# A change to a kernel

A Trainium2 kernel in Tile for eight cores. Each change is traced through the code before it is run; then its result is given, and at the end why.

## The inputs

From the reference program:

~~~python
D_MODEL = 1024
BATCH = 1
SEQ = 512
DEPTH = 2
GRID_W = 64
CTX_LEN = 256
HEAD_DIM = 64
N_GROUPS = 4
GROUP_W = D_MODEL // N_GROUPS
A_HEADS = GROUP_W // HEAD_DIM
A_KV_HEADS = A_HEADS // 2
A_WINDOW = 128
BLK = 128
CONV_CH = GROUP_W
CONV_K = 31
C_HEADS = GROUP_W // HEAD_DIM
C_QK_DIM = HEAD_DIM // 2
C_V_DIM = HEAD_DIM
D_HEADS = GROUP_W // HEAD_DIM
NA_KH = 8
NA_KW = 16
FFN_HIDDEN = -(-8 * D_MODEL // (3 * 256)) * 256
PROJ_SIZES = (A_HEADS * HEAD_DIM, A_KV_HEADS * HEAD_DIM, A_KV_HEADS * HEAD_DIM,
              2 * CONV_CH,
              C_HEADS * 2 * C_QK_DIM, C_HEADS * 2 * C_QK_DIM, C_HEADS * C_V_DIM,
              D_HEADS * HEAD_DIM, D_HEADS * HEAD_DIM, D_HEADS * HEAD_DIM)
IN_WIDTH = sum(PROJ_SIZES)
SPLIT_IDX = tuple(int(v) for v in np.cumsum(PROJ_SIZES)[:-1])
MIX_WIDTH = A_HEADS * HEAD_DIM + CONV_CH + C_HEADS * C_V_DIM + D_HEADS * HEAD_DIM
ROPE_BASE = 10000.0
EPS = 1e-6
NEG_INF = -1e30
_drawn_inputs = setup_float32
def setup_float32(seed: int = 0) -> dict:
    key = jax.random.key(0)
    ks = jax.random.split(key, 25)
    nrm = lambda k, shape, s: jax.random.normal(k, shape, jnp.float32) * s
    D, F = D_MODEL, FFN_HIDDEN
    return {
        'x': nrm(ks[0], (BATCH, SEQ, D), 1.0),
        'c': nrm(ks[1], (BATCH, D), 1.0),
        'ctx': nrm(ks[2], (BATCH, CTX_LEN, D), 1.0),
        'c_ctx': nrm(ks[3], (D,), 1.0),
        'norm1_g': 1.0 + nrm(ks[4], (DEPTH, D), 0.1),
        'norm2_g': 1.0 + nrm(ks[5], (DEPTH, D), 0.1),
        'w_ada': nrm(ks[6], (DEPTH, D, 6 * D), 0.5 * D ** -0.5),
        'b_ada': nrm(ks[7], (DEPTH, 6 * D), 0.02),
        'w_in': nrm(ks[8], (DEPTH, D, IN_WIDTH), D ** -0.5),
        'w_out': nrm(ks[9], (DEPTH, MIX_WIDTH, D), MIX_WIDTH ** -0.5),
        'attn_sink': nrm(ks[10], (DEPTH, A_HEADS), 1.0),
        'conv_w': nrm(ks[11], (DEPTH, CONV_K, 1, CONV_CH), CONV_K ** -0.5),
        'conv_b': nrm(ks[12], (DEPTH, CONV_CH), 0.02),
        'conv_ln_g': 1.0 + nrm(ks[13], (DEPTH, CONV_CH), 0.1),
        'conv_ln_b': nrm(ks[14], (DEPTH, CONV_CH), 0.02),
        'diff_lq1': nrm(ks[15], (DEPTH, C_QK_DIM), 0.1),
        'diff_lk1': nrm(ks[16], (DEPTH, C_QK_DIM), 0.1),
        'diff_lq2': nrm(ks[17], (DEPTH, C_QK_DIM), 0.1),
        'diff_lk2': nrm(ks[18], (DEPTH, C_QK_DIM), 0.1),
        'diff_subln_g': 1.0 + nrm(ks[19], (DEPTH, C_V_DIM), 0.1),
        'na_rpb': nrm(ks[20], (DEPTH, D_HEADS, 2 * NA_KH - 1, 2 * NA_KW - 1), 0.1),
        'w_gate': nrm(ks[21], (DEPTH, D, F), D ** -0.5),
        'w_up': nrm(ks[22], (DEPTH, D, F), D ** -0.5),
        'w_down': nrm(ks[23], (DEPTH, F, D), F ** -0.5),
        'final_g': 1.0 + nrm(ks[24], (D,), 0.1),
    }
def setup_float32(seed=0):
    import zlib
    import numpy as np
    out = dict(_drawn_inputs(seed))
    spreads = {}
    factors = {'norm1_g': 2.672,
     'attn_sink': 64.0,
     'conv_b': 8.0,
     'conv_ln_g': 3.744,
     'conv_ln_b': 8.0,
     'diff_lq1': 8.0,
     'diff_lk1': 8.0,
     'diff_lq2': 8.0,
     'diff_lk2': 7.139,
     'diff_subln_g': 3.607,
     'na_rpb': 8.0}
    for name, (base, spread) in spreads.items():
        noise = np.random.default_rng([zlib.crc32(name.encode()), seed]).standard_normal(out[name].shape)
        drawn = base * np.exp(spread * noise) if base else spread * noise
        out[name] = __import__('jax').numpy.asarray(drawn.astype(out[name].dtype))
    for name, factor in factors.items():
        out[name] = (out[name] * factor).astype(out[name].dtype)
    return out
def setup_inputs():
    return {k: jnp.asarray(v).astype(jnp.bfloat16) for k, v in setup_float32(0).items()}
~~~

## The kernel

This version passes the check below. Parts that the changes do not touch are left out, as marked.

~~~python
import math
from contextlib import ExitStack
import ml_dtypes
import numpy as np
import concourse.bass as bass
from concourse import mybir
BF = mybir.dt.bfloat16
F32 = mybir.dt.float32
AF = mybir.ActivationFunctionType
ALU = mybir.AluOpType
AX = mybir.AxisListType
ALLC = ("core_a", "core_b", "hbm")
# ... lines 13 to 32 left out
def _consts():
# ... lines 34 to 68 left out
    addc = np.concatenate([add1.reshape(2, 128, 896), add2.reshape(2, 128, 896)], axis=2)
# ... lines 70 to 86 left out
def kernel(tc, ins, outs):
    nc = tc.nc
    V, A, T, G, SP = nc.vector, nc.scalar, nc.tensor, nc.gpsimd, nc.sync
    C = {k: nc.inline_tensor(v, name=f"tab_{k}") for k, v in _consts().items()}
    with ExitStack() as es:
        P = es.enter_context(tc.sbuf_pool(name="persist", bufs=1))
        W = es.enter_context(tc.sbuf_pool(name="work", bufs=2))
        PB = es.enter_context(tc.psum_pool(name="psb", bufs=3))
        PQ = es.enter_context(tc.psum_pool(name="pss", bufs=2))
        def big(name, dt=F32, n=1024):
            return PB.tile([128, n], dt, name=name, tag="big")
        def small(name, dt=F32, n=512):
            return PQ.tile([128, n], dt, name=name, tag="small")
        def mm(out, lhsT, rhs, start, stop):
            T.matmul(out, lhsT=lhsT, rhs=rhs, start=start, stop=stop)
# ... lines 102 to 106 left out
        def run(*gens):
            for g in gens:
                for _ in g:
                    pass
        rows = P.tile([128, 128], BF, name="rows")
# ... lines 112 to 124 left out
        A.dma_start(out=rows[0:8, :], in_=ins["c"].rearrange("o (k p) -> (o k) p", p=128))
        A.dma_start(out=rows[8:16, :], in_=ins["c_ctx"].rearrange("(k p) -> k p", p=128))
# ... lines 127 to 131 left out
            t = P.tile([128, 8, 768], BF, name=f"wada{l}", tag="wada")
# ... lines 133 to 138 left out
        wada0, _ = load_ada(0)
        load_x(SP, 1)
        off = dict(c=0, cc=8, n1=16, n2=32, fg=48, cb=56, lg=60, lb=64)
        G.dma_start(out=rows[16:32, :], in_=ins["norm1_g"].rearrange("l (k p) -> (l k) p", p=128))
        G.dma_start(out=brow[:], in_=ins["b_ada"].rearrange("l (k p) -> (l k) p", p=128))
        G.dma_start(out=rpb[:], in_=ins["na_rpb"].rearrange("l o r c -> l (o r c)").partition_broadcast(64))
        def load_rows():
            G.dma_start(out=rows[32:48, :], in_=ins["norm2_g"].rearrange("l (k p) -> (l k) p", p=128))
            G.dma_start(out=rows[48:56, :], in_=ins["final_g"].rearrange("(k p) -> k p", p=128))
            for nm, ap in (("cb", ins["conv_b"]), ("lg", ins["conv_ln_g"]), ("lb", ins["conv_ln_b"])):
                G.dma_start(out=rows[off[nm] : off[nm] + 4, :], in_=ap.rearrange("l (k p) -> (l k) p", p=128))
        for q, nm in enumerate(("diff_lq1", "diff_lk1", "diff_lq2", "diff_lk2")):
            G.dma_start(out=lqk[:, q, :], in_=ins[nm].rearrange("l f -> (l f)").partition_broadcast(128))
        def load_small():
            for l in range(2):
                G.dma_start(out=cw31[:, 32 * l : 32 * l + 32], in_=ins["conv_w"][l, :, 0, :])
            G.dma_start(out=sink[:], in_=ins["attn_sink"].rearrange("l o -> (l o)").partition_broadcast(128))
            for l in range(2):
                G.dma_start(out=subg[64:128, l : l + 1], in_=ins["diff_subln_g"][l].rearrange("(p o) -> p o", o=1))
# ... lines 158 to 183 left out
        def load_wo(l):
            src = ins["w_out"][l]
            wo[l] = P.tile([128, 10, 1024], BF, name=f"wo_{l}", tag="wo")
            return [
                SP.dma_start(out=wo[l][:, 8:10, :], in_=src[256:512].rearrange("(t p) f -> p t f", p=128)),
                SP.dma_start(out=wo[l][0:64, 4:8, :], in_=src[768:1024].rearrange("(t p) f -> p t f", p=64)),
                SP.dma_start(out=wo[l][0:64, 0:4, :], in_=src[0:256].rearrange("(t p) f -> p t f", p=64)),
                SP.dma_start(out=wo[l][64:128, 0:4, :], in_=src[512:768].rearrange("(t p) f -> p t f", p=64)),
            ]
        def load_ffn(l):
            wg[l] = P.tile([128, 8, 352], BF, name=f"wg_{l}", tag="wg")
            wu[l] = P.tile([128, 8, 352], BF, name=f"wu_{l}", tag="wu")
            wd[l] = P.tile([128, 3, 1024], BF, name=f"wd_{l}", tag="wd")
            return [
                SP.dma_start(out=wg[l][:], in_=ins["w_gate"][l].rearrange("(k p) f -> p k f", p=128)),
                SP.dma_start(out=wu[l][:], in_=ins["w_up"][l].rearrange("(k p) f -> p k f", p=128)),
                SP.dma_start(out=wd[l][:, 0:2, :], in_=ins["w_down"][l, 0:256].rearrange("(t p) f -> p t f", p=128)),
                SP.dma_start(out=wd[l][0:96, 2, :], in_=ins["w_down"][l, 256:352]),
            ]
        rope = P.tile([128, 2048], BF, name="rope")
        addc = P.tile([128, 2, 14, 64], BF, name="addc")
# ... lines 205 to 211 left out
        def load_addc():
            SP.dma_start(
                out=addc[:].rearrange("p a b c -> p (a b c)"),
                in_=C["addc"][bass.ds(b, 1)].rearrange("o p f -> (o p) f"),
# ... lines 216 to 220 left out
        ident = misc[:, 0:128]
# ... lines 222 to 236 left out
        G.memset(zeros[:], 0.0)
# ... lines 238 to 243 left out
        A.preload_act_table_set("natural_log_exp_and_others")
        warm = small("warm")
        for _ in range(20):
            mm(warm[:, 0:128], ones_d[:], ones_d[:], True, True)
        def spin(ps, n):
            for _ in range(n):
                mm(ps[:, 0:448], ones_d[:], misc[:, 0:448], True, True)
# ... lines 251 to 256 left out
        G.memset(KA[64:65, :], 1.0)
        G.memset(KC[32:33, :], 1.0)
# ... lines 259 to 264 left out
        def rsqrt(out, in_, scale=1.0):
            p0, n = in_.start_partition(), in_.shape[0]
            A.activation(out, in_, AF.Ln, bias=epsc[p0 : p0 + n, :], scale=scale)
            A.activation(out, out, AF.Exp, scale=-0.5)
        def sigmoid(out, in_):
            p0, n = in_.start_partition(), in_.shape[0]
            q0, m = out.start_partition(), out.shape[0]
            A.activation(out, in_, AF.Relu, bias=limc[p0 : p0 + n, :])
            A.activation(out, out, AF.Exp, scale=-1.0, bias=limc[q0 : q0 + m, :])
            A.activation(out, out, AF.Ln, bias=1.0)
            A.activation(out, out, AF.Exp, scale=-1.0)
# ... lines 276 to 285 left out
        vec = P.tile([128, 68], F32, name="vec")
        pv0 = small("pv0", BF, 1024)
        T.transpose(pv0[:, 0:16], rows[0:16, :], ident[0:16, 0:16])
        V.tensor_copy(vec[:, 0:16], pv0[:, 0:16])
        vcol = lambda nm, i, n=8: vec[:, off[nm] + i : off[nm] + i + n]
        scv = P.tile([128, 8, 2], BF, name="scv")
        e1 = W.tile([128, 16], F32, name="e1", bufs=1)
        mods = [P.tile([128, 48, 2], F32, name=f"mods{l}") for l in range(2)]
        gains = [P.tile([128, 2, 8, 2], F32, name=f"gains{l}") for l in range(2)]
        bada = P.tile([128, 2, 48], F32, name="bada")
        def ada(l, q, wt):
            pm = small(f"pm{l}{q}")
            j0, n = 2 * q, 2 + 2 * q
            for j in range(n):
                for k in range(8):
                    o = 128 * (j0 + j)
                    mm(pm[:, 2 * j : 2 * j + 2], wt[:, k, o : o + 128], scv[:, k, :], k == 0, k == 7)
            ms = W.tile([128, 8], F32, name="ms")
            done = A.copy(ms[:, 0 : 2 * n], pm[:, 0 : 2 * n])
            send(f"mr{l}{q}", mr[l][q][:], ms[:, 0 : 2 * n], repeat="R p f -> S p R f")
            return done
        def ada_finish(l, q):
            a, z = ((0, 16), (16, 48))[q]
            V.tensor_tensor(
                mods[l][:, a:z, :], mr[l][q][:].rearrange("p r (j s) -> p (r j) s", s=2),
                bada[:, l, a:z].unsqueeze(2).to_broadcast([128, z - a, 2]), ALU.add,
            )
            V.scalar_tensor_tensor(
                gains[l][:, q], mods[l][:, 24 * q + 8 : 24 * q + 16, :], 1.0,
                vcol(("n1", "n2")[q], 8 * l).unsqueeze(2).to_broadcast([128, 8, 2]), ALU.add, ALU.mult,
# ... lines 316 to 319 left out
        def square(c, t, act):
            o = ssq[:, 2 * c + t : 2 * c + t + 1]
            junk = W.tile([128, 1024], BF, name="junka" if act else "junkv", tag="t2k", bufs=3)
            if act:
                A.activation(junk[:], xr[c][:, t, :], AF.Square, accum_out=o)
            else:
                V.scalar_tensor_tensor(junk[:], xr[c][:, t, :], 1.0, xr[c][:, t, :], ALU.mult, ALU.mult, accum_out=o)
        def rnorm(c):
            rsqrt(rr6[:, 2 * c : 2 * c + 2], ssq[:, 2 * c : 2 * c + 2], scale=1.0 / 1024)
        def diags(c, eng):
            dg = W.tile([128, 2, 2, 128], BF, name="dg")
            for t in range(2):
                r = rr6[:, 2 * c + t : 2 * c + t + 1]
                eng.tensor_scalar(dg[:, t, 0, :], ident, r, None, op0=ALU.mult)
                if eng is V:
                    V.scalar_tensor_tensor(dg[:, t, 1, :], ident, r, dg[:, t, 0, :], ALU.mult, ALU.subtract)
                else:
                    df = W.tile([128, 128], F32, name="df", tag="t1k", bufs=8)
                    eng.tensor_scalar(df[:], ident, r, None, op0=ALU.mult)
                    eng.tensor_tensor(dg[:, t, 1, :], df[:], dg[:, t, 0, :], ALU.subtract)
            return dg
        def xpose(c, dg):
            out = []
            for n, a in ((4, 0), (2, 4), (2, 6)) if c == 1 else ((4, 0), (4, 4)):
                ps = (small if n == 2 else big)(f"px{c}{a}")
                for k in range(n):
                    for t in range(2):
                        for hl in range(2):
                            o = 256 * k + 128 * t
                            f = 128 * (a + k)
                            mm(ps[:, o : o + 128], xr[c][:, t, f : f + 128], dg[:, t, hl, :], hl == 0, hl == 1)
                out += [ps[:, 256 * k : 256 * k + 256] for k in range(n)]
            return out
        def modulate0(c, px, eng):
            s = int(c == 2)
            for k in range(4) if eng is V else range(4, 8):
                g, m = gains[0][:, 0, k, s : s + 1], mods[0][:, k, s : s + 1]
                if eng is A:
                    A.activation(H0[c][:, k, :], px[k], AF.Identity, bias=m, scale=g)
                else:
                    V.tensor_scalar(H0[c][:, k, :], px[k], g, m, op0=ALU.mult, op1=ALU.add)
# ... lines 361 to 363 left out
        e_tab = [[None, None], [None, None]]
# ... lines 365 to 367 left out
        def bias_rows():
            for l in range(2):
                src = rpb[:, l, :]
                rev = bass.AP(src.tensor, src.offset + 464, [list(src.ap[0]), [-1, 465]])
                for w, ap in ((0, rev), (1, src)):
                    A.mul(brep[:, 48 + 465 * (2 * l + w) : 513 + 465 * (2 * l + w)], ap, colc[0:64, 1:2])
                yield
        def bias_write():
            SP.dma_start(out=bscr[:], in_=brep[:])
        def bias_read(l):
            for w in range(2):
                e_tab[l][w] = P.tile([128, 14, 64], BF, name=f"e{l}_{w}", tag=f"e{w}")
                for pb in range(2):
                    o = 48 + 465 * (2 * l + w) + 31 * (1 - pb) + 15
                    base = bscr[:]
                    SP.dma_start(
                        out=e_tab[l][w][64 * pb : 64 * pb + 64],
                        in_=bass.AP(base.tensor, base.offset + o, [[PITCH - 1, 64], [31, 14], [1, 64]]),
                    )
        def bias_add(l):
            for w in range(2):
                V.tensor_tensor(e_tab[l][w][:], e_tab[l][w][:], addc[:, w], ALU.add)
        nsink = P.tile([128, 2], F32, name="nsink")
        psink = P.tile([128, 2], F32, name="psink")
        coef = P.tile([128, 2], F32, name="coef")
        sg = P.tile([128, 2], F32, name="sg")
        diag = [P.tile([128, 8, 128], BF, name=f"diag{l}") for l in range(2)]
        def scalars():
            G.tensor_scalar(psink[:], sink[:], colc[:, 0:1], colc[:, 2:3], op0=ALU.mult, op1=ALU.subtract)
            G.tensor_scalar(nsink[:], psink[:], -1.0, None, op0=ALU.mult)
            pr = W.tile([128, 2, 2, 32], F32, name="lqkp", bufs=1)
            lv = lqk[:].rearrange("p q (l f) -> p q l f", l=2)
            G.tensor_tensor(pr[:, 0], lv[:, 0], lv[:, 1], ALU.mult)
            G.tensor_tensor(pr[:, 1], lv[:, 2], lv[:, 3], ALU.mult)
            yield
            sm = W.tile([128, 2, 2], F32, name="lsum", bufs=1)
            V.tensor_reduce(sm[:], pr[:], axis=AX.X, op=ALU.add)
            A.activation(sm[:], sm[:], AF.Exp)
            for l in range(2):
                li = 0.8 - 0.6 * math.exp(-0.3 * l)
                G.tensor_tensor(coef[:, l : l + 1], sm[:, 1, l : l + 1], sm[:, 0, l : l + 1], ALU.subtract)
                G.tensor_scalar(coef[:, l : l + 1], coef[:, l : l + 1], -li, colc[:, 1:2], op0=ALU.add, op1=ALU.mult)
                G.tensor_scalar(coef[:, l : l + 1], coef[:, l : l + 1], colc[:, 0:1], None, op0=ALU.add)
                G.tensor_scalar(sg[64:128, l : l + 1], subg[64:128, l : l + 1], 1.0 - li, None, op0=ALU.mult)
            yield
        def conv_diag(l):
            wr = W.tile([31, 128], BF, name="wr")
            G.tensor_tensor(
                wr[:].rearrange("p (j c) -> p j c", j=4), tapm[0:31].rearrange("p (j c) -> p j c", j=4),
                cw31[:, 32 * l : 32 * l + 32].unsqueeze(1).to_broadcast([31, 4, 32]), ALU.mult,
            )
            pw = small(f"pcw{l}")
            mm(pw[:, 0:8], wr[:], tapg[0:31], True, True)
            cwt = W.tile([128, 8], BF, name="cwt")
            A.copy(cwt[:], pw[:, 0:8])
            G.tensor_tensor(
                diag[l][:], cmask.unsqueeze(1).to_broadcast([128, 8, 128]),
                cwt[:].unsqueeze(2).to_broadcast([128, 8, 128]), ALU.mult,
            )
        xT = P.tile([128, 8, 96], F32, name="xT")
        def own_tokens():
            px = small("pxo", BF, 1024)
            pxv = px[:, 0:768].rearrange("p (k t) -> p k t", k=8)
            for k in range(8):
                T.transpose(pxv[:, k, :], xin[:, 128 * k : 128 * k + 128], ident[0:96, 0:96])
            V.tensor_copy(xT[:], pxv)
        def strm(c):
            return int(c == 2)
        def norm_stats(cols):
# ... lines 437 to 439 left out
            pm = small("pnorm")
            for q in range(2):
                A.activation(sq[:, 4 * q : 4 * q + 4, 0:n], xT[:, 4 * q : 4 * q + 4, a:z], AF.Square)
                for k in range(4 * q, 4 * q + 4):
                    mm(pm[:, 0:n], ones_d[:], sq[:, k, 0:n], k == 0, k == 7)
            r = W.tile([128, 96], F32, name="rn")
            rsqrt(r[:, 0:n], pm[:, 0:n])
# ... lines 447 to 451 left out
        def norm_gather(l, n, chunks, dsts, keys):
# ... lines 453 to 455 left out
            for i, c in enumerate(chunks):
# ... lines 457 to 459 left out
                V.tensor_tensor(hs[:], xgs[i][:], mods[l][:, 24 * n : 24 * n + 8, s : s + 1].to_broadcast([128, 8, 32]), ALU.add)
                send(keys[i], dsts[i][:].rearrange("p k (r t) -> p k r t", r=8), hs[:], repeat="R p k t -> S p k R t")
        def fold(ap, nch):
            if len(ap.shape) == 2:
                return ap[:, 0 : 256 * nch].rearrange("p (c s t) -> p c s t", s=8, t=32)
            return ap.rearrange("p s (c t) -> p c s t", t=32)
        def proj(w, c, H, name):
            ps = small(name)
            for k in range(8):
                mm(ps[:, 0:256], w[:, k, :], H[:, k, :], k == 0, k == 7)
            return ps
        def proj_c(l, c, H, st):
            s = slice(256 * c, 256 * c + 256)
            ps = (big if l == 0 and c == 0 else small)(f"p2{c}")
            for k in range(8):
                mm(ps[:, 0:256], w2[l][:, k, :], H[:, k, :], k == 0, k == 7)
# ... lines 476 to 478 left out
            A.copy(raw2[:, s], ps[:, 0:256])
            yield
            if c < 2:
                mm(ps[0:64, 256:512], perm2[0:64, :], raw2[0:64, s], True, True)
# ... lines 483 to 486 left out
                G.tensor_tensor(KC[0:32, s], ta[32:64], tb[32:64], ALU.add)
                V.tensor_tensor(QC[0:32, s], ta[0:32], tb[0:32], ALU.add)
# ... lines 489 to 492 left out
            yield
# ... lines 494 to 497 left out
        def glu_out(nch, st):
            ge, raw2 = st["ge"], st["raw2"]
            G.tensor_tensor(rep0[0:32, 15:527], ge[64:96, 0:512], raw2[64:96, 0:512], ALU.mult)
            if nch == 3:
                G.tensor_tensor(rep0[0:32, 559:815], ge[64:96, 512:768], raw2[64:96, 512:768], ALU.mult)
        def proj_a(l, c, H, st):
            s = slice(256 * c, 256 * c + 256)
            ps = proj(w1[l], c, H, f"p1{c}")
            if c < 2:
                raw1 = W.tile([128, 256], BF, name="raw1")
                A.copy(raw1[:], ps[:, 0:256])
                yield
                mm(ps[:, 256:512], perm1, raw1[:], True, True)
                ta1 = W.tile([128, 256], F32, name="ta1", tag="t1k", bufs=8)
                tb1 = W.tile([128, 256], F32, name="tb1", tag="t1k", bufs=8)
                V.tensor_tensor(ta1[:], ps[:, 0:256], rope[:, 256 * c : 256 * c + 256], ALU.mult)
                V.tensor_tensor(tb1[:], ps[:, 256:512], rope[:, 512 + 256 * c : 768 + 256 * c], ALU.mult)
                G.tensor_tensor(KA[0:64, s], ta1[0:64], tb1[0:64], ALU.add)
                V.tensor_tensor(QA[0:64, s], ta1[64:128], tb1[64:128], ALU.add)
            else:
                A.copy(KA[0:64, s], ps[0:64, 0:256])
                if l == 0:
                    A.mul(QA[0:64, s], ps[64:128, 0:256], 0.125)
            yield
        def proj_v(l, c, H):
            ps = small(f"pv{c}")
            for t in range(2):
                for k in range(8):
                    mm(ps[:, 128 * t : 128 * t + 128], H[:, k, 128 * t : 128 * t + 128], wv[l][:, k, :], k == 0, k == 7)
            pvw = ps[:, 0:256].rearrange("p (t w f) -> p t w f", t=2, w=2)
            A.copy(VA[:, 2 * c : 2 * c + 2, 0:64], pvw[:, :, 0, :])
            A.mul(VC[:, 2 * c : 2 * c + 2, 64:128], pvw[:, :, 1, :], coef[:, l : l + 1])
        def conv_rep(l, q_ctx):
            n = 828 if q_ctx else 540
            px = big("px")
            for j in range(4):
                mm(px[32 * j : 32 * j + 32, 0:512], ident[0:32, 0:32], rep0[0:32, j : j + 512], True, True)
                mm(px[32 * j : 32 * j + 32, 512:n], ident[0:32, 0:32], rep0[0:32, 512 + j : n + j], True, True)
            A.copy(rep[:, 0:n], px[:, 0:n])
        def conv_out(l, q_ctx, nch):
            cs = W.tile([128, 8, 32 * nch], BF, name=f"cs{l}", tag="t15", bufs=7)
            for i, (a, n) in enumerate(((0, 512), (544, 256)) if q_ctx else ((0, 512),)):
                pc = small("pc")
                for g in range(8):
                    mm(pc[:, 0:n], diag[l][:, g, :], rep[:, a + 4 * g : a + 4 * g + n], g == 0, g == 7)
                V.tensor_copy(fold(cs[:], nch)[:, 2 * i : 2 * i + n // 256], pc[:, 0:n].rearrange("p (c s t) -> p c s t", s=8, t=32))
                yield
            send(f"cr{l}", cr[l][:], cs[:], rearrange="R p S f -> S p R f")
            yield
        def conv_norm(l, nt, st):
            pcv = small("pcv")
            for ct in range(2):
                for r in range(4):
                    mm(pcv[:, nt * ct : nt * ct + nt], ident, cr[l][:, 4 * ct + r, :], r == 0, r == 3)
            cx = W.tile([128, 2, nt], BF, name=f"cx{l}", bufs=1, tag="cx")
            for ct in range(2):
                V.tensor_scalar(cx[:, ct, :], pcv[:, nt * ct : nt * ct + nt], vcol("cb", 2 * l + ct, 1), None, op0=ALU.add)
            yield
            pmu = small("pmu")
            for ct in range(2):
                mm(pmu[:, 0:nt], ones_c[:], cx[:, ct, :], ct == 0, ct == 1)
            cd = W.tile([128, 2, nt], F32, name=f"cd{l}", bufs=1, tag="cd")
            V.tensor_tensor(cd[:], cx[:], pmu[:, 0:nt].unsqueeze(1).to_broadcast([128, 2, nt]), ALU.subtract)
            csq = W.tile([128, 2, nt], BF, name=f"csq{l}", bufs=1, tag="csq")
            A.activation(csq[:], cd[:], AF.Square)
            yield
            pvr = small("pvr")
            for ct in range(2):
                mm(pvr[:, 0:nt], ones_c[:], csq[:, ct, :], ct == 0, ct == 1)
            rr = W.tile([128, nt], F32, name=f"rr{l}", bufs=1, tag="rr")
            rsqrt(rr[:], pvr[:, 0:nt])
            V.tensor_tensor(cd[:], cd[:], rr[:].unsqueeze(1).to_broadcast([128, 2, nt]), ALU.mult)
            for ct in range(2):
                V.tensor_scalar(
                    cd[:, ct, :], cd[:, ct, :], vcol("lg", 2 * l + ct, 1), vcol("lb", 2 * l + ct, 1), op0=ALU.mult, op1=ALU.add
                )
            ce = W.tile([128, 2, nt], F32, name=f"ce{l}", bufs=1, tag="ce")
            sigmoid(ce[:], cd[:])
            yc = W.tile([128, 2, nt], BF, name=f"yc{l}", bufs=1, tag="yc")
            V.tensor_tensor(yc[:], cd[:], ce[:], ALU.mult)
            st["yc"] = yc
            yield
        KQ = ((KA, QA, 64), (KC, QC, 32))
        def att_max(l, which, q_ctx, st):
            K, Q, d = KQ[which]
            nmx = W.tile([128, 6], F32, name=f"nmx{which}")
            st[which] = nmx
            for t in range(4):
                ps = big("s")
                q = Q[:, 128 * t : 128 * t + 128]
                mm(ps[:, 0:512], q, K[:, 0:512], True, which == 1)
                if which == 0:
                    mm(ps[:, 0:512].rearrange("p (a f) -> p a f", a=8), ident, e_tab[l][1][:, 6 - 2 * t : 14 - 2 * t, :], False, True)
                mm(ps[:, 512:768], q, K[:, 512:768], True, True)
                V.tensor_reduce(nmx[:, t : t + 1], ps[:, 0:768], axis=AX.X, op=ALU.max, negate=True)
                yield
            if q_ctx:
                ps = small("sc")
                for t in range(2):
                    mm(ps[:, 256 * t : 256 * t + 256], Q[:, 512 + 128 * t : 640 + 128 * t], K[:, 512:768], True, True)
                V.tensor_reduce(nmx[:, 4:6], ps[:].rearrange("p (a f) -> p a f", a=2), axis=AX.X, op=ALU.max, negate=True)
            yield
        def att_aug(l, which, q_ctx, st):
            K, Q, d = KQ[which]
            nq, w = 6 if q_ctx else 4, 2 - which
            nmx = st[which]
            nmb = W.tile([128, 6, w], BF, name=f"nmb{which}")
            if which == 0:
                V.tensor_scalar(nmb[:, 0:nq, 0], nmx[:, 0:nq], nsink[:, l : l + 1], None, op0=ALU.min)
                A.activation(nmb[:, 0:nq, 1], nmb[:, 0:nq, 0], AF.Exp, bias=psink[:, l : l + 1])
            else:
                V.tensor_copy(nmb[:, 0:nq, 0], nmx[:, 0:nq])
            yield
            pt = small("mt", BF, 1024)
            for t in range(nq):
                T.transpose(pt[d : d + w, 128 * t : 128 * t + 128], nmb[:, t, :], ident)
            st["aug", which] = A.copy(Q[d : d + w, 0 : 128 * nq], pt[d : d + w, 0 : 128 * nq])
            yield
        def att_exp(l, which, q_ctx, st):
            K, Q, d = KQ[which]
            if "PT" not in st:
                st["PT"] = P.tile([128, 2, 6, 512], BF, name=f"PT{l}", tag="wada")
            PT = st["PT"][:, which]
            for kp in range(3):
                ps = big("st")
                for u in range(2):
                    kt = 2 * kp + u
                    o = ps[:, 512 * u : 512 * u + 512]
                    bias = which == 0 and kt < 4
                    mm(o, K[:, 128 * kt : 128 * kt + 128], Q[:, 0:512], True, not bias)
                    if bias:
                        mm(o.rearrange("p (a f) -> p a f", a=8), ident, e_tab[l][0][:, 6 - 2 * kt : 14 - 2 * kt, :], False, True)
                A.activation(PT[:, 2 * kp : 2 * kp + 2, :].rearrange("p a f -> p (a f)"), ps[:], AF.Exp)
                yield
# ... lines 632 to 641 stand in the diff
            PT = st["PT"][:, which]
            Vt = (VA, VC)[which]
            nch = 3 if q_ctx else 2
            n = 256 * nch
            po = big("po")
            for kt in range(6):
                mm(po[:, 0:512], Vt[:, kt, :], PT[:, kt, :], kt == 0, which == 1 and kt == 5)
            if which == 1:
                yield
            PTc = st["P", which][1]
            if which == 0:
                mm(po[:, 0:512], selrow[64:66, :], QA[64:66, 0:512], False, True)
            if q_ctx:
                for u in range(2):
                    mm(po[:, 512:768], Vt[:, 4 + u, :], PTc[:, u, :], u == 0, which == 1 and u == 1)
                if which == 0:
                    mm(po[:, 512:768], selrow[64:66, :], QA[64:66, 512:768], False, True)
            yield
            o, d = (0, 64) if which == 0 else (64, 0)
            rd = W.tile([128, 768], F32, name="rd", tag="rd", bufs=1)
            A.activation(rd[o : o + 64, 0:n], po[d : d + 64, 0:n], AF.Ln)
            A.activation(rd[o : o + 64, 0:n], rd[o : o + 64, 0:n], AF.Exp, scale=-1.0)
            out = fold(ys[o : o + 64], nch)
            num, den = fold(po[o : o + 64], nch), fold(rd[o : o + 64], nch)
            V.tensor_tensor(out, num, den, ALU.mult)
            yield
        def subln(l, nt):
            yp = yr[l][:].rearrange("p (q u) f -> p q u f", u=2)
            oc = W.tile([128, 4, nt], F32, name=f"oc{l}", tag="t15", bufs=7)
            V.tensor_tensor(oc[64:128], yp[64:128, :, 0, :], yp[64:128, :, 1, :], ALU.add)
            oq = W.tile([128, 4, nt], BF, name=f"oq{l}", bufs=1, tag="oq")
            V.tensor_tensor(oq[64:128], oc[64:128], oc[64:128], ALU.mult)
            yield
            pn = small("pn")
            mm(pn[64:128, 0 : 4 * nt], ones_h[64:128, :], oq[64:128].rearrange("p a f -> p (a f)"), True, True)
            rh = W.tile([128, 4 * nt], F32, name=f"rh{l}", tag="t15", bufs=7)
            rsqrt(rh[64:128, :], pn[64:128, 0 : 4 * nt])
            V.scalar_tensor_tensor(
                yp[64:128, :, 0, :], oc[64:128], sg[64:128, l : l + 1],
                rh[64:128, :].rearrange("p (a f) -> p a f", a=4), ALU.mult, ALU.mult,
            )
# ... lines 683 to 689 stand in the diff
            def part(m, ts):
                o = 512 * (m // 4) + nt * (m % 4)
                for t in ts:
                    kk = 64 if 4 <= t < 8 else 128
                    rhs = yc[:, t - 8, :] if t >= 8 else yr[l][0:kk, 2 * (t - 4) + 1, :] if t >= 4 else yr[l][:, 2 * t, :]
                    mm(pw[:, o : o + nt], wo[l][0:kk, t, 128 * m : 128 * m + 128], rhs, False, t == 3 and m % 4 == 3)
            for m in range(8):
                part(m, (8, 9))
            for hf in range(2):
                for m in range(4 * hf, 4 * hf + 4):
                    part(m, (4, 5, 6, 7, 0, 1, 2, 3))
                pv4 = pw[:, 512 * hf : 512 * hf + 4 * nt].rearrange("p (m t) -> p m t", t=nt)
                tmp = W.tile([128, 4, 96], F32, name="rtmp", tag="t15", bufs=7)
                for a, z, s in [(0, 64, 0)] + ([(64, 96, 1)] if nt > 64 else []):
                    V.tensor_tensor(
                        tmp[:, :, a:z], pv4[:, :, a:z],
                        mods[l][:, g0 + 4 * hf : g0 + 4 * hf + 4, s : s + 1].to_broadcast([128, 4, z - a]), ALU.mult,
                    )
                xs = xT[:, 4 * hf : 4 * hf + 4, 0:nt]
                V.tensor_tensor(xs, xs, tmp[:, :, 0:nt], ALU.add)
        def mixer_send(l, H, st):
            q_ctx = l == 0
            nch = 3 if q_ctx else 2
            nt = 32 * nch
            if l:
                G.memset(QC[32:33, :], 0.0)
                G.memset(QA[64:66, :], 0.0)
                for c in range(2):
                    gc, ga = proj_c(l, c, H[c], st), proj_a(l, c, H[c], st)
                    next(gc), next(ga), next(gc), next(ga)
                    proj_v(l, c, H[c])
                run(proj_c(l, 2, H[2], st))
            mc = att_max(l, 1, q_ctx, st)
            next(mc)
            next(mc)
# ... lines 725 to 752 stand in the diff
                A.copy(vec[:, 32:68], pv2[:, 32:68])
# ... lines 754 to 789 stand in the diff
        def gate_up(l, H, wait=0):
            hT = W.tile([128, 3, 256], BF, name="hT", tag="t15", bufs=7)
            pg = big("pg")
            pu = small("pu")
            spin(pg, wait)
            for j, w in ((0, wg[l]), (1, wu[l])):
                for t in range(2):
                    for k in range(8):
                        o = 512 * j + 256 * t
                        mm(pg[:, o : o + 256], w[:, k, 128 * t : 128 * t + 128], H[:, k, :], k == 0, k == 7)
            for j, w in ((0, wg[l]), (1, wu[l])):
                for k in range(8):
                    mm(pu[0:96, 256 * j : 256 * j + 256], w[:, k, 256:352], H[:, k, :], k == 0, k == 7)
# ... lines 803 to 810 left out
        def down(l, c, hT):
            snd = W.tile([128, 8, 8, 32], BF, name="snd", tag="snd")
            for q in range(2):
                ps = big("dn")
                for m in range(4 * q, 4 * q + 4):
                    for t in range(3):
                        kk = 128 if t < 2 else 96
                        o = 256 * (m % 4)
                        mm(ps[:, o : o + 256], wd[l][0:kk, t, 128 * m : 128 * m + 128], hT[0:kk, t, :], t == 0, t == 2)
                f = V.tensor_copy if q == 0 else A.copy
# ... lines 821 to 826 left out
        def collect(l, c):
            pa = small("pa")
            for r in range(8):
                mm(pa[:, 0:256], ident, rcv[l][c][:, r].rearrange("p m t -> p (m t)"), r == 0, r == 7)
# ... lines 831 to 837 left out
            V.tensor_tensor(xs, xs, tmp[:], ALU.add)
        bias_pad()
        square(0, 1, False)
        square(0, 0, True)
        sigmoid(e1[:], vec[:, 0:16])
        rnorm(0)
        G.tensor_tensor(
            scv[:].rearrange("p k s -> p s k"), e1[:].rearrange("p (s k) -> p s k", s=2),
            vec[:, 0:16].rearrange("p (s k) -> p s k", s=2), ALU.mult,
        )
        sent = ada(0, 0, wada0)
        load_core()
        G.tensor_copy(colc[:], core[:, 128:132])
# ... lines 851 to 859 left out
        pv1 = small("pv1", BF, 1024)
        T.transpose(pv1[:, 0:32], rows[0:32, :], ident[0:32, 0:32])
        T.transpose(pv1[:, 128:224], brow[:], ident[0:96, 0:96])
        dg = diags(0, V)
        px0 = xpose(0, dg)
        V.tensor_copy(vec[:, 16:32], pv1[:, 16:32])
        V.tensor_copy(bada[:].rearrange("p a b -> p (a b)"), pv1[:, 128:224])
# ... lines 867 to 889 stand in the diff
        st0 = {}
        c0 = proj_c(0, 0, H0[0], st0)
        next(c0)
        rnorm(2)
        run(scal)
# ... lines 895 to 900 stand in the diff
        next(a0)
        px2 = xpose(2, dg)
        next(c1)
        modulate0(2, px2, V)
        modulate0(2, px2, A)
        a1 = proj_a(0, 1, H0[1], st0)
        next(a1)
        proj_v(0, 0, H0[0])
        next(a1)
        c2 = proj_c(0, 2, H0[2], st0)
        next(c2)
        next(c2)
        glu(st0, 0, 512)
        mixer_send(0, H0, st0)
        bias_read(1)
        conv_diag(1)
        cmA.__exit__(None, None, None)
        H2 = [[P.tile([128, 8, 256], BF, name=f"H2_{l}{c}", tag=f"r{3 * l + c}") for c in range(3 - l)] for l in range(2)]
        rcv = [[P.tile([128, 8, 8, 32], BF, name=f"rcv{l}{c}", tag=f"r{5 + 3 * l + c}") for c in range(3 - l)] for l in range(2)]
        H1 = [P.tile([128, 8, 256], BF, name=f"H1_{c}", tag=f"r{10 + c}") for c in range(3)]
        names = ["mr10", "mr11", "cr1", "yc1", "ya1"]
        names += [f"h2{l}{c}" for l in range(2) for c in range(3 - l)]
        names += [f"d{l}{c}" for l in range(2) for c in range(3 - l)] + [f"h1{c}" for c in range(3)]
        cmB = tc.collective(
            replica_groups=GROUPS, sems=len(names),
            shared_outs=[mr[1][0][:], mr[1][1][:], cr[1][:], yr[1][:]] + [t[:] for t in H2[0] + H2[1] + rcv[0] + rcv[1] + H1],
# ... lines 927 to 929 left out
        mixer_finish(0, st0)
# ... lines 931 to 939 left out
        load_wo(1)
# ... lines 941 to 944 left out
        ada(1, 0, wada1)
        collect(0, 0)
        down(0, 2, own[2])
        ada(1, 1, wada1)
# ... lines 949 to 952 left out
        bias_add(1)
# ... lines 954 to 956 left out
        load_ffn(1)
# ... lines 958 to 965 left out
        with tc.collective(replica_groups=GROUPS, sems=2, shared_outs=[og[:]], stream="out") as co:
            for c in range(2):
# ... lines 968 to 972 left out
                pf = small("pf", BF, 1024)
                for k in range(8):
                    T.transpose(pf[0:32, 128 * k : 128 * k + 128], xf[:, k, :], ident)
                of = W.tile([64, 1024], BF, name="of", tag="t2k", bufs=3)
                o = slice(32 * c, 32 * c + 32)
                V.tensor_copy(of[o, :], pf[0:32, :])
                inc = co.remote_dma_broadcast_einops(og[o], of[o], remote_sem=co.sems[c], repeat="R p f -> S p R f")
                co.wait_inc(co.sems[c], inc, acquire=[og[o]])
# ... lines 981 to 984 left out
~~~

## The check

Each version is built for the chip and then run in the instruction-level simulator with its race detector on. The run must end, and the outputs must be finite and agree with the reference within bounds. A version can fail by a data race, a semaphore race, a deadlock, NaN or inf, wrong values, a read of memory that it has not written, or a refusal by the build. The simulator fills memory that was never written with NaN and refuses most reads of bytes that still belong to an earlier tile. Tile gives a tile its slot at its first write; tiles of one tag take their slots in the order in which the code first writes them, while other ready work may be reordered; a deadlock over slots is found when the kernel is built.

## Change 1, to the kernel above

~~~diff
--- before.py
+++ after.py
@@ -632,10 +632,10 @@
             PTc = None
             if q_ctx:
                 PTc = W.tile([128, 2, 256], BF, name="PTc")
-                ps = small("stc")
+                ps = big("stc")
                 for u in range(2):
                     mm(ps[:, 256 * u : 256 * u + 256], K[:, 512 + 128 * u : 640 + 128 * u], Q[:, 512:768], True, True)
-                A.activation(PTc[:].rearrange("p a f -> p (a f)"), ps[:], AF.Exp)
+                A.activation(PTc[:].rearrange("p a f -> p (a f)"), ps[:, 0:512], AF.Exp)
             st["P", which] = (PT, PTc)
             yield
         def att_pv(l, which, q_ctx, ys, st):
@@ -683,7 +683,7 @@
             yield
         def out_proj(l, nt, st):
             nch = nt // 32
-            pw, yc = st["pw"], st["yc"]
+            pw, yc = big("pw"), st["yc"]
             g0 = 16
             for hf in range(2):
                 mm(pw[:, 512 * hf : 512 * hf + 4 * nt], zeros[:], misc[:, 0 : 4 * nt], True, False)
@@ -725,28 +725,28 @@
             next(mc)
             if l == 0:
                 proj_v(l, 1, H[1])
-                ada(0, 1, wada0)
-            run(proj_a(l, 2, H[2], st))
+            next(mc)
             next(mc)
             glu(st, 512 if l == 0 else 0, 256 * nch)
+            glu_out(nch, st)
+            run(proj_a(l, 2, H[2], st))
             if l == 0:
+                conv_diag(0)
                 bias_add(0)
-            next(mc)
-            proj_v(l, 2, H[2])
             ma, ec, gc, ga = att_max(l, 0, q_ctx, st), att_exp(l, 1, q_ctx, st), att_aug(l, 1, q_ctx, st), att_aug(l, 0, q_ctx, st)
-            glu_out(nch, st)
             next(gc)
             next(ma)
-            if l == 0:
-                conv_diag(0)
             next(gc)
             next(ma)
             next(ec)
             conv_rep(l, q_ctx)
             next(ma)
             next(ec)
+            proj_v(l, 2, H[2])
             next(ma)
             next(ec)
+            if l == 0:
+                ada(0, 1, wada0)
             if l == 0:
                 pv2 = small("pv2", BF, 1024)
                 T.transpose(pv2[:, 0:68], rows[0:68, :], ident[0:68, 0:68])
@@ -754,36 +754,35 @@
             next(ma)
             next(ga)
             next(ec)
+            next(ga)
             ys = W.tile([128, 8, nt], BF, name=f"ys{l}", tag="t15", bufs=7)
             pv = att_pv(l, 1, q_ctx, ys, st)
-            next(pv)
-            next(ga)
-            next(pv)
             co, ea = conv_out(l, q_ctx, nch), att_exp(l, 0, q_ctx, st)
             next(ea)
+            next(ea)
+            next(pv)
+            next(pv)
             next(co)
             next(ea)
+            run(co)
             next(pv)
             send(f"yc{l}", yr[l][64:128], ys[64:128], rearrange="R p S f -> S p R f")
-            run(co)
             run(ea)
             cn, sn = conv_norm(l, nt, st), subln(l, nt)
+            next(cn)
             pv = att_pv(l, 0, q_ctx, ys, st)
             next(pv)
             next(cn)
             next(sn)
             next(pv)
             send(f"ya{l}", yr[l][0:64], ys[0:64], rearrange="R p S f -> S p R f")
-            st["pw"] = big("pw")
-            spin(st["pw"], 3)
-            next(cn)
+            spin(small("spin"), 12)
             next(sn)
-            spin(st["pw"], 4)
             next(cn)
             if l == 0:
                 own_tokens()
                 ada_finish(0, 1)
-            spin(st["pw"], 4)
+            spin(small("spin"), 12)
             return st
         def mixer_finish(l, st):
             out_proj(l, 96 if l == 0 else 64, st)
@@ -867,23 +866,19 @@
         square(1, 0, True)
         square(1, 1, False)
         br = bias_rows()
+        rnorm(1)
         next(br)
-        rnorm(1)
+        next(br)
         dg = diags(1, V)
         px1 = xpose(1, dg)
         scal = scalars()
         next(scal)
-        run(br)
         load_ada2(0, wada0)
         load_own()
-        bias_write()
-        bias_read(0)
-        load_wo(0)
-        load_ffn(0)
         ada_finish(0, 0)
-        square(2, 0, True)
         modulate0(0, px0, V)
         modulate0(0, px0, A)
+        square(2, 0, True)
         square(2, 1, False)
         modulate0(1, px1, A)
         modulate0(1, px1, V)
@@ -895,6 +890,11 @@
         dg = diags(2, V)
         a0 = proj_a(0, 0, H0[0], st0)
         next(a0)
+        run(br)
+        bias_write()
+        bias_read(0)
+        load_wo(0)
+        load_ffn(0)
         next(c0)
         c1 = proj_c(0, 1, H0[1], st0)
         next(c1)
~~~

### Trace

1. Hunks in order.
 - `att_exp`: `stc` moves from tag "small" (1 bank, 2 slots) to "big" (2 banks, 3 slots); the exp reads `ps[:, 0:512]`.
 - `out_proj`: `pw` is now a fresh `big("pw")` instead of `st["pw"]`.
 - `mixer_send`, first part: `ada(0, 1, wada0)`, `proj_a(l, 2)`, `proj_v(l, 2)`, `glu_out`, `conv_diag(0)` and `next(mc)` change places.
 - `mixer_send`, second part: `ga`, `ea`, `pv`, `co`, `cn` are stepped in another order; `spin` writes two "small" tiles, and `st["pw"]` is gone.
 - Main body: `rnorm(1)`, the `br` steps, `square(2, 0, True)`, and the DMA group `bias_write` to `load_ffn(0)` move.

2. Is `stc` legal in a big slot? Two matmuls, u=0 and u=1, write columns 0:256 and 256:512 of the first bank, both with start set. The second start clears the bank's written-bits and no data, as the PSUM page of the Trainium skill states; each group is a single matmul, so nothing accumulates later. The exp reads 512 columns, both written, into PTc of 2·256 = 512. The unwritten second bank is unread. Shapes agree.

3. Does `pw` get initialised? `mm(pw[:, 512 * hf : 512 * hf + 4 * nt], zeros[:], misc[:, 0 : 4 * nt], True, False)` covers 384 columns per bank for nt=96 and 256 for nt=64. `part` then accumulates at offset nt·(m%4), reaching at most 4·nt. The reader `pv4` takes the same 4·nt. The only printed use of `st["pw"]` was in `out_proj` and the removed `spin` lines, so no dangling name remains.

4. Generator counts, by hand. Line 725, the hunk's first context line, is a third `next(mc)`, so `mc` is stepped at 723, 724, 725, then twice: five. `att_max` yields four times in its loop and once after the context part, so `nmx[:, 4:6]` is written before `gc`'s first step reads `nmx[:, 0:6]`. `ma`: five `next(ma)` lines, after which `next(ga)` runs. `gc`: two. `ga`: two, now both before `ea`'s first step, so QA rows 64:66 carry the augment before the second exponent pass reads them, and after the last `ma` needed their old value.

5. `ec`: steps kp=0, 1, 2, then the `stc` step that sets `st["P", 1]`. Four `next(ec)` remain, all ahead of `pv = att_pv(l, 1, ...)`, whose second step reads `st["P", which][1]`. `ea`: three steps plus `run(ea)`, ending before `att_pv(l, 0)` starts. First `pv`: three steps (mm, context, divide), and `send(f"yc{l}"...)` follows the third. Second `pv`: two, since `which == 1` gates the first yield; `ya` goes after the second. `co`: `next` then `run` finishes both halves and the send at l=0, and also at l=1 with one half. `cn`: three, `sn`: two; `st["yc"]` is set in `cn`'s third step, before `out_proj` reads it.

6. Moved producers. `proj_v(l, 2)` writes `VA[:, 4:6]` and `VC[:, 4:6]`; first readers are `Vt[:, kt, :]` in `att_pv`, later. `proj_a(l, 2)` writes KA columns 512:768 before the first `next(ma)` reads them. `glu` precedes `glu_out`, which precedes `conv_rep`, the reader of `rep0`. `conv_diag(0)` precedes `conv_out`. `bias_add(0)` precedes `ma`. Each reader is still after its writer in code, so the tracked dependencies order them.

7. Does `ada(0, 1, wada0)` still have its weights? The suspicion is serious: `PT` is `P.tile([128, 2, 6, 512], BF, ..., tag="wada")` in a pool with bufs=1, and `wada0` is `[128, 8, 768]` under the same tag. Both are 12288 bytes per partition: one slot. Before the change `ada(0, 1, wada0)` came ahead of the first write of PT; now `next(ec)` has issued the exp of kp=0, 1 and 2 into PT before `ada` appears. So those exps wait for the slot that `wada0` holds until the later `ada` matmuls are done. No overwriting follows, because the release depends on all accessors. The question is a slot cycle.

8. Test of that cycle. The `ada(0, 1)` matmuls need `scv`, `wada0` (loaded by `load_ada2`) and `pm01`, a small tile. Smalls written ahead of `pm01`: `mt` of `gc`, then `proj_v`'s tile; with two slots `pm01` needs `mt` free. `mt` is freed by `A.copy(Q[...])`, which does not touch PT. `proj_v`'s tile needs H and `wv` only. None waits on an exp.

9. Big tag while the exps are blocked: st0 holds slot 1. `px` of `conv_rep` takes a second and is freed by `A.copy(rep...)`; `s` t=2 takes the third and is freed by its reduce; st1 takes one and holds it; `s` t=3 uses the remaining slot and frees it; st2 takes it. All three are then held by st0, st1, st2, and the next big is `stc`, after `ada` in code. `A.copy(rep...)` sits after exp 0 on the scalar engine in code, but it is ready and independent, and ready work may be reordered ahead of a tile awaiting its slot. So the `ada` matmuls become ready, `wada0` is released, PT gets its slot, and the exps drain. No cycle; the cost is a stall. Were scalar work kept strictly in code order, st1 would wait for `px` behind exp 0, and that would close a cycle; this is the thin spot.

10. Later slots. `po` of the first `pv` is live across `ea`'s kp=2 step: two bigs of three. `stc` of `ea` opens after `po` has been divided in code. The second `po` meets no other big until `pw`. Smalls `pcv`, `pmu`, `pn`, `pvr`, `pc` are each finished inside one step. The two spin tiles are written by 12 matmuls over 448 columns (one bank) and never read, as the printed `warm` tile also is; each frees after its last matmul. Tag "t15": `cs` is first written before `ys`, within seven slots.

11. Sends. `cr0` now precedes `yc0`; each has its own key. `next(cn)` reads `cr[l]` after `run(co)` sent it, and `mr01` is sent before `ada_finish(0, 1)`. The body of `send` is left out, so its wait is not judged.

12. Main body. The two `next(br)` write both layers' rows of `brep`; the later `run(br)` only exhausts the generator. `bias_write` then `bias_read(0)` keep their order and precede `mixer_send`. `load_wo(0)` and `load_ffn(0)` still precede `out_proj` and `gate_up`. `square(2, 0)` writes `ssq` column 4 ahead of `rnorm(2)`. `ada_finish(0, 0)` still precedes all `modulate0`. px0 (two bigs) and px1 (one big, two smalls) fill the slots with no new PSUM tile among them.

13. Weighing. No unwritten read, shape fault or count error turned up. The riskiest access is PT's first write against `wada0`'s late readers; it closes because `mm(pm[:, 2 * j : 2 * j + 2], wt[:, k, o : o + 128], scv[:, k, :], k == 0, k == 7)` depends on nothing that waits for PT. If that reasoning is too generous, a slot deadlock at build would be first. The forecast is a pass.

Verdict before the run: it passes the check (chance of passing: 72 in 100).

### Result

The version deadlocked.

~~~text
concourse.bass_interp.DeadlockException: Deadlock detected!
Tile PT0_795 (needed by I-799, InstActivation from kernel.py::630) is waiting for a slot of tag 'wada' of pool 'persist' (bufs=1); all of that tag's slots are held by wada0_125.
Tile s_838 (needed by I-839, InstMatmult from kernel.py::101) is waiting for a slot of tag 'big' of pool 'psb' (bufs=3); all of that tag's slots are held by px_800, st_796, st_815.
Tile e1_0_1067 (needed by I-1068, InstDMACopy from kernel.py::383) is waiting for a slot of tag 'e0' of pool 'persist' (bufs=1); all of that tag's slots are held by e0_0_563.
If the tiles on a line above must be live at the same time, raise bufs= for their tag or give some of them another tag.
Core 0, ins I-809, InstTensorCopy from kernel.py::536 deadlocked waiting for instruction I-799, InstActivation from kernel.py::630 to start in instruction I-809
Core 0, ins I-818, InstActivation from kernel.py::630 deadlocked waiting for instruction I-809, InstTensorCopy from kernel.py::536 to start in instruction I-818
Core 0, ins I-836, InstTensorCopy from kernel.py::528 deadlocked waiting for instruction I-818, InstActivation from kernel.py::630 to start in instruction I-836
Core 0, ins I-837, InstActivation from kernel.py::529 deadlocked waiting for instruction I-836, InstTensorCopy from kernel.py::528 to start in instruction I-837
Core 0, ins I-840, InstMatmult from kernel.py::101 deadlocked waiting for instruction I-839, InstMatmult from kernel.py::101 to start in instruction I-840
Core 0, ins I-841, InstMatmult from kernel.py::101 deadlocked waiting for instruction I-840, InstMatmult from kernel.py::101 to start in instruction I-841
Core 0, ins I-842, InstTensorReduce from kernel.py::592 deadlocked waiting for instruction I-840, InstMatmult from kernel.py::101 to complete in instruction I-842
Core 0, ins I-842, InstTensorReduce from kernel.py::592 deadlocked waiting for instruction I-841, InstMatmult from kernel.py::101 to complete in instruction I-842
[cut]
~~~

## Trying a fix

Step 9 found this cycle and discounted it. PT0_795 waits for wada0_125; exp I-818 waits behind copy I-809, behind exp I-799, so px_800, st_796 and st_815 stay held and s_838 starves before `ada`. The `ada` call must precede the first `next(ec)`; the e0 line likely only follows.

~~~diff
--- before.py
+++ after.py
@@ -739,4 +739,6 @@
             next(gc)
             next(ma)
+            if l == 0:
+                ada(0, 1, wada0)
             next(ec)
             conv_rep(l, q_ctx)
@@ -746,6 +748,4 @@
             next(ma)
             next(ec)
-            if l == 0:
-                ada(0, 1, wada0)
             if l == 0:
                 pv2 = small("pv2", BF, 1024)
~~~

The last reads of `wada0` now precede PT's first write in code, so for its slot the first exp waits for matmuls that need `scv`, the loaded weights and `pm01`, a small slot freed by earlier copies. Big tiles then drain in code order on the scalar engine. No tile or space is added. What remains is a fault hidden behind the deadlock, such as a semaphore race from `cr0` going ahead of `yc0`; the left-out `send` keeps that open. Chance of passing: 84 in 100.

The patched version passed the check.

The run confirms that `ada(0, 1, wada0)` ahead of the first `next(ec)` removes the deadlock, and no second fault shows; the patched version was not run on a chip. This cures the fault, and the call still stands later than before the change. The run does not show that the call "must precede the first `next(ec)`": the cycle needs the ada matmuls to stand behind TensorE work that waits for a slot which the blocked exp keeps from being freed. Nor do all big tiles drain "on the scalar engine": the `s` tiles are freed by a `V.tensor_reduce`. Against the cause's "Step 9 found this cycle": step 9 let st1 wait for `px`, but `st_815` was placed and `s` waited.

## Why change 1 failed

A tile in a single-slot tag keeps its slot until its last reader is done, and here the scalar copies placed behind the blocked exp did not pass it, so `px_800` kept its slot, `s_838` got none, and the ada matmuls, the last readers of `wada0`, stayed behind I-839 on TensorE. The rule comes from the code and the message. Before the change `ada(0, 1, wada0)` stood ahead of every `next(ec)`, so nothing that the ada matmuls needed lay behind an exp into PT.

On a chip. The build stops while the instructions are being ordered, so no program exists and nothing reaches a chip.

The trace in hindsight. Step 7 found the shared tag, the late `ada` and the equal 12288 bytes. Step 8's "None waits on an exp" is false: I-836, the copy out of `proj_v`'s tile, waits in the message for exp I-818 to start. The step also leaves out that the ada matmuls stand after I-839 on TensorE. Step 9 then counted on reordering that did not take place here: "ready work may be reordered ahead of a tile awaiting its slot." Its conclusions "So the `ada` matmuls become ready" and "No cycle" are false.

Its next sentence names the case of strict order, but at the wrong tile. Its slot count rested on the same assumption: "`s` t=3 uses the remaining slot" holds only if `px` is free. With `px` held, st0, st1 and `px` make three of three.

With each engine's work kept strictly in code order, the printed order leads to this: `next(ec)`, `conv_rep`, `next(ma)`, `next(ec)`, `proj_v`, `next(ma)`, `next(ec)`, then `ada`. Step 13's "depends on nothing that waits for PT" is false for the same reason: it looked only at the inputs of the ada matmul, not at the TensorE work placed before it. The counts of five `mc` and four `ec` steps hold. The patched version keeps the rest of the new order and passed.

To carry over. When a change moves the last reader of a tile past the first write of another tile that needs its slot, follow the blocked writer's engine in code order and count which other slots its later instructions free. Then see whether the moved reader stands, on its own engine, behind work that waits for one of those slots. Do not dismiss the cycle on reordering where the engine's order may be fixed, as by a manual schedule.
